# A change to a kernel

A Trainium2 kernel in Tile for eight cores. Each change is traced through the code before it is run; then its result is given, and at the end why.

## The inputs

From the reference program:

~~~python
D_MODEL = 1024
BATCH = 1
SEQ = 512
DEPTH = 1
HEAD_DIM = 64
DILATED_GROUPS = ((128, 1), (512, 4), (2048, 16))
N_DIL = len(DILATED_GROUPS)
HEADS_PER_GROUP = 8
N_ATTN_HEADS = N_DIL * HEADS_PER_GROUP
ATTN_WIDTH = N_ATTN_HEADS * HEAD_DIM
ATTN_OUT_WIDTH = HEADS_PER_GROUP * HEAD_DIM
ATTN_BLOCK = 128
N_REL_BUCKETS = 32
REL_MAX_DISTANCE = 2048
D_INNER = 2 * D_MODEL
SSM_HEAD_DIM = 64
N_SSM_HEADS = D_INNER // SSM_HEAD_DIM
N_SSM_GROUPS = 4
HEADS_PER_SSM_GROUP = N_SSM_HEADS // N_SSM_GROUPS
D_STATE = 128
CONV_WIDTH = 4
SSD_CHUNK = 128
XBC_WIDTH = D_INNER + 2 * N_SSM_GROUPS * D_STATE
N_BRANCHES = 2
D_FF = -(-8 * D_MODEL // (3 * 256)) * 256
IN_PROJ_WIDTH = 3 * ATTN_WIDTH + D_INNER + XBC_WIDTH + N_SSM_HEADS + N_BRANCHES * D_MODEL
EPS = 1e-6
kernel_name = "hybrid_dilated_attn_ssd_gated_block"
_drawn_inputs = setup_float32
def setup_float32(seed: int = 0) -> dict:
    key = jax.random.key(0)
    ks = jax.random.split(key, 20)
    f32 = jnp.float32
    nrm = lambda k, shape, scale: jax.random.normal(k, shape, f32) * scale
    dt0 = jnp.exp(jax.random.uniform(ks[5], (DEPTH, N_SSM_HEADS), f32, math.log(1e-3), math.log(1e-1)))
    return {
        "x": nrm(ks[0], (BATCH, SEQ, D_MODEL), 1.0),
        "norm1_w": 1.0 + nrm(ks[1], (DEPTH, D_MODEL), 0.02),
        "w_in": nrm(ks[2], (DEPTH, D_MODEL, IN_PROJ_WIDTH), D_MODEL ** -0.5),
        "conv_w": nrm(ks[3], (DEPTH, CONV_WIDTH, XBC_WIDTH), CONV_WIDTH ** -0.5),
        "conv_b": nrm(ks[4], (DEPTH, XBC_WIDTH), 0.02),
        "dt_bias": dt0 + jnp.log(-jnp.expm1(-dt0)),
        "a_log": jnp.log(jax.random.uniform(ks[6], (DEPTH, N_SSM_HEADS), f32, 1.0, 16.0)),
        "d_skip": 1.0 + nrm(ks[7], (DEPTH, N_SSM_HEADS), 0.1),
        "ssm_norm_w": 1.0 + nrm(ks[8], (DEPTH, D_INNER), 0.02),
        "w_attn_branch": nrm(ks[9], (DEPTH, ATTN_OUT_WIDTH, D_MODEL), ATTN_OUT_WIDTH ** -0.5),
        "w_ssm_branch": nrm(ks[10], (DEPTH, D_INNER, D_MODEL), D_INNER ** -0.5),
        "w_out": nrm(ks[11], (DEPTH, D_MODEL, D_MODEL), D_MODEL ** -0.5),
        "norm2_w": 1.0 + nrm(ks[12], (DEPTH, D_MODEL), 0.02),
        "w_ffn_in": nrm(ks[13], (DEPTH, D_MODEL, 2 * D_FF), D_MODEL ** -0.5),
        "w_ffn_out": nrm(ks[14], (DEPTH, D_FF, D_MODEL), D_FF ** -0.5),
        "rel_bias": nrm(ks[15], (N_REL_BUCKETS, N_ATTN_HEADS), 0.5),
        "final_norm_w": 1.0 + nrm(ks[16], (D_MODEL,), 0.02),
    }
def setup_float32(seed=0):
    import zlib
    import numpy as np
    out = dict(_drawn_inputs(seed))
    spreads = {}
    factors = {'norm1_w': 3.174,
     'conv_b': 3.836,
     'ssm_norm_w': 5.367,
     'norm2_w': 4.333,
     'final_norm_w': 23.35,
     'd_skip': 41.698}
    for name, (base, spread) in spreads.items():
        noise = np.random.default_rng([zlib.crc32(name.encode()), seed]).standard_normal(out[name].shape)
        drawn = base * np.exp(spread * noise) if base else spread * noise
        out[name] = __import__('jax').numpy.asarray(drawn.astype(out[name].dtype))
    for name, factor in factors.items():
        out[name] = (out[name] * factor).astype(out[name].dtype)
    return out
def setup_inputs():
    return {k: jnp.asarray(v).astype(jnp.bfloat16) for k, v in setup_float32(0).items()}
~~~

## The kernel

This version passes the check below. Lines that stand in the diff are not repeated here, as marked.

~~~python
import numpy as np
import ml_dtypes
import concourse.bass as bass
from concourse import mybir
BF = mybir.dt.bfloat16
F32 = mybir.dt.float32
ACT = mybir.ActivationFunctionType
ALU = mybir.AluOpType
AX = mybir.AxisListType
EPS = 1e-6
ALL = ("core_a", "core_b", "hbm")
NEG = -1e30
def input_shard_spec():
    return {
        "w_attn_branch": (None, None, ALL),
        "w_ssm_branch": (None, None, ALL),
        "w_out": (None, None, ALL),
        "w_ffn_out": (None, None, ALL),
    }
def _bucket(d):
    d = np.asarray(d)
    df = np.maximum(d, 1).astype(np.float32)
    large = 16 + (np.log(df / np.float32(16)) / np.float32(np.log(2048 / 16)) * np.float32(16)).astype(np.int32)
    large = np.minimum(large, 31)
    return np.where(d < 16, d, large)
EW = 640
def _consts():
    i = np.arange(128)
    ident = (i[:, None] == i[None, :])
    flip = (i[:, None] + i[None, :] == 127)
    tri = (i[:, None] <= i[None, :])
    strict = (i[:, None] > i[None, :])
    ones = np.ones((128, 128))
    c = np.concatenate([ident, flip, tri, strict, ones], axis=1).astype(np.float32)
    oh = np.zeros((33, 3, EW), np.float32)
    s = 511 - np.arange(EW)
    for g, (window, dil) in enumerate(((128, 1), (512, 4), (2048, 16))):
        ok = (s >= 0) & (s % dil == 0) & (s <= window)
        b = _bucket(np.clip(s, 0, None))
        oh[b[ok], g, np.nonzero(ok)[0]] = 1.0
        oh[32, g, ~ok] = 1.0
    return c.astype(ml_dtypes.bfloat16), oh.reshape(33, 3 * EW).astype(ml_dtypes.bfloat16)
def kernel(tc, ins, outs):
    nc = tc.nc
    G8 = [list(range(8))]
    cst_np, oh_np = _consts()
    cst_d = nc.inline_tensor(cst_np, name="kc_cst")
    oh_d = nc.inline_tensor(oh_np, name="kc_oh")
    escr = nc.dram_tensor("kc_escr", [3, EW], BF)
    pid = nc.sync.partition_id()
    grp = pid // 2
    x = ins["x"]
    w_in = ins["w_in"]
    out = outs[0]
    wk = w_in[0, :, :].rearrange("(k p) c -> p k c", p=128)
    OQ, OK_, OV, OZ, OX, ODT, OG = 0, 1536, 3072, 4608, 6656, 9728, 9760
    from contextlib import ExitStack
    es = ExitStack()
    with es:
        es.enter_context(nc.allow_non_contiguous_dma(reason="parameter columns"))
        es.enter_context(nc.allow_low_precision(reason="bf16 operands"))
        P1 = es.enter_context(tc.sbuf_pool(name="p1", bufs=1))
        PS = es.enter_context(tc.psum_pool(name="ps", bufs=1))
        esA = ExitStack()
        PA = esA.enter_context(tc.sbuf_pool(name="pa", bufs=1))
        WA = esA.enter_context(tc.sbuf_pool(name="wa2", bufs=2))
        W2 = esA.enter_context(tc.sbuf_pool(name="w2", bufs=2))
        def sa(shape, dt, name, tag=None):
            return PA.tile(shape, dt, name=name, tag=tag or name)
        def sb(shape, dt, name):
            return P1.tile(shape, dt, name=name)
        def big(name, shape=(128, 512), dt=F32):
            return PS.tile(list(shape), dt, name=name, tag="big", bufs=5)
        def sm(name, shape=(128, 512), dt=F32):
            return PS.tile(list(shape), dt, name=name, tag="sm", bufs=3)
# ... lines 76 to 82 stand in the diff
        nc.vector.memset(wrm[:], 0.0)
        for t in range(4):
# ... lines 85 to 123 stand in the diff
        nhalf = sb([128, 4], F32, "nhalf")
        nc.gpsimd.memset(nhalf[:], -0.5)
        def rsqrt(dst, src_ap, n):
            nc.gpsimd.tensor_tensor(out=dst, in0=src_ap, in1=nhalf[:, 0:n], op=ALU.pow)
        ysnd = [sb([128, 258], BF, f"ysnd{t}") for t in range(4)]
        ybuf = [sb([128, 8, 258], BF, f"ybuf{t}") for t in range(4)]
        asnd = [sb([64, 128], BF, f"asnd{t}") for t in range(4)]
        abuf = [sb([64, 8, 128], BF, f"abuf{t}") for t in range(4)]
        msnd = [sb([128, 128], BF, f"msnd{t}") for t in range(4)]
# ... lines 133 to 144 stand in the diff
        sems = list(cc.sems)
        def allgather(dst, src):
# ... lines 147 to 155 stand in the diff
        pw = big("pw")
# ... lines 157 to 163 stand in the diff
            junk = W2.tile([128, 1024], BF, name="junk", tag="ot")
            if t < 3:
                nc.scalar.activation(out=junk[:], in_=x_sb[t][:], func=ACT.Square, accum_out=ssq[:, t:t + 1])
            else:
                nc.vector.tensor_tensor_reduce(out=junk[:], in0=x_sb[t][:], in1=x_sb[t][:], scale=1.0, scalar=0.0,
# ... lines 169 to 181 stand in the diff
        rs = sb([128, 4], F32, "rs")
        ms = sb([128, 4], F32, "ms")
        nc.vector.tensor_scalar(out=ms[:], in0=ssq[:], scalar1=4.0 / 1024, scalar2=4 * EPS, op0=ALU.mult, op1=ALU.add)
# ... lines 185 to 194 stand in the diff
            wm = wxs if m < 2 else wbc
            ps = big("psp")
# ... lines 197 to 214 stand in the diff
        dgl4 = W2.tile([128, 4, 128], BF, name="dgl4", tag="sg")
        for t in range(4):
            ts_ = slice(t * 128, (t + 1) * 128)
            dgh = dgh4[:, t, :]
            nc.scalar.activation(out=dgh, in_=ident, func=ACT.Copy, scale=rs[:, t:t + 1])
            dgl = dgl4[:, t, :]
            nc.vector.scalar_tensor_tensor(out=dgl, in0=ident, scalar=rs[:, t:t + 1], in1=dgh, op0=ALU.mult, op1=ALU.subtract)
        ps1 = proj_conv(1)
        for t in range(4):
            ts_ = slice(t * 128, (t + 1) * 128)
# ... lines 225 to 244 stand in the diff
        zs = [sa([128, 256], BF, f"zs{c}") for c in range(4)]
        dtr = sb([128, 4, 4], F32, "dtr")
        for c in range(4):
            ps = big("pst")
            for k in range(8):
                nc.tensor.matmul(ps[:, 0:452], xT[:, k, c * 128:(c + 1) * 128], wt[:, k, 0:452], start=(k == 0), stop=(k == 7))
            nc.vector.scalar_tensor_tensor(out=dtr[:, c, :], in0=ps[:, 192:196], scalar=rs[:, c:c + 1], in1=hpf[:, 0, :], op0=ALU.mult, op1=ALU.add)
            zt = WA.tile([128, 256], F32, name="zt")
            nc.scalar.activation(out=zt[:], in_=ps[:, 196:452], func=ACT.Tanh, scale=hr[:, c:c + 1])
            nc.vector.scalar_tensor_tensor(out=zs[c][:], in0=zt[:], scalar=1.0, in1=ps[:, 196:452], op0=ALU.add, op1=ALU.mult)
            nc.scalar.activation(out=vt[c][:], in_=ps[:, 0:192], func=ACT.Copy, scale=rs[:, c:c + 1])
        dtf = dtr[:].rearrange("p c h -> p (c h)")
        nabs = sb([128, 16], F32, "nabs")
        nc.vector.scalar_tensor_tensor(out=nabs[:], in0=dtf, scalar=-1.0, in1=dtf, op0=ALU.mult, op1=ALU.min)
        ex = sb([128, 20], F32, "ex")
        nc.scalar.activation(out=ex[:, 16:20], in_=hpf[:, 1, :], func=ACT.Exp)
        nc.scalar.activation(out=ex[:, 0:16], in_=nabs[:], func=ACT.Exp)
        nega = ex[:, 16:20]
        lnv = sb([128, 16], F32, "lnv")
        nc.scalar.activation(out=lnv[:], in_=ex[:, 0:16], func=ACT.Ln, bias=1.0)
        dt = sb([128, 4, 4], F32, "dt")
        nc.vector.scalar_tensor_tensor(out=dt[:].rearrange("p c h -> p (c h)"), in0=dtf, scalar=0.0, in1=lnv[:], op0=ALU.max, op1=ALU.add)
        dta = sb([128, 16], BF, "dta")
        nc.vector.scalar_tensor_tensor(out=dta[:].rearrange("p (c h) -> p c h", h=4), in0=dt[:], scalar=-1.0,
                                       in1=nega.unsqueeze(1).to_broadcast([128, 4, 4]), op0=ALU.mult, op1=ALU.mult)
        dec = sb([128, 3, 4, 4], F32, "dec")
        mva = sa([128, 4, 4, 128], BF, "mva", tag="wxs")
        mv = [mva[:, c, :, :] for c in range(4)]
        for c in range(4):
            (nc.vector if c == 0 else nc.gpsimd).tensor_tensor(
                out=mv[c], in0=tri.unsqueeze(1).to_broadcast([128, 4, 128]),
                in1=dta[:, 4 * c:4 * c + 4].unsqueeze(2).to_broadcast([128, 4, 128]), op=ALU.mult)
        dD = sa([128, 2, 128], BF, "dD")
        for h in range(4):
            t_, o_ = h // 2, 64 * (h % 2)
            nc.gpsimd.tensor_scalar(out=dD[:, t_, o_:o_ + 64], in0=ident[:, o_:o_ + 64], scalar1=hpf[:, 2, h:h + 1], scalar2=None, op0=ALU.mult)
        wg = sa([128, 8, 256], BF, "wg")
        for j in range(2):
            nc.sync.dma_start(out=wg[:, :, 128 * j:128 * j + 128], in_=wk[:, :, bass.ds(pid * 128 + (OG + 1024 * j), 128)])
        nwo = sb([128, 2], BF, "nwo")
        nc.sync.dma_start(out=nwo[:], in_=ins["ssm_norm_w"][0, bass.ds(pid * 256, 256)].rearrange("(p k) -> p k", k=2))
        w2o = sb([128, 1], BF, "w2o")
        nc.sync.dma_start(out=w2o[:], in_=ins["norm2_w"][0, bass.ds(pid * 128, 128)].rearrange("(p k) -> p k", k=1))
        ws = sb([128, 16, 128], BF, "ws")
        nc.sync.dma_start(out=ws[:].rearrange("p (s k) c -> p s k c", k=2), in_=ins["w_ssm_branch"][0, :, :].rearrange("(s p k) c -> p s k c", p=128, k=2))
        wa = sb([64, 8, 128], BF, "wa")
        nc.sync.dma_start(out=wa[:], in_=ins["w_attn_branch"][0, :, :].rearrange("(s p) c -> p s c", p=64))
        wo = sb([128, 8, 128], BF, "wo")
        nc.sync.dma_start(out=wo[:], in_=ins["w_out"][0, :, :].rearrange("(s p) c -> p s c", p=128))
        xo = sb([128, 4, 128], BF, "xo")
        nc.sync.dma_start(out=xo[:], in_=x[0, :, :].rearrange("(t p) c -> p t c", p=128)[:, :, bass.ds(pid * 128, 128)])
        wf = sb([128, 8, 704], BF, "wf")
# ... lines 297 to 303 stand in the diff
        fwo = sb([128, 128], BF, "fwo")
        nc.sync.dma_start(out=fwo[:], in_=ins["final_norm_w"][bass.ds(pid * 128, 128)].unsqueeze(0).to_broadcast([128, 128]))
        nwf = sb([128, 2], F32, "nwf")
        nc.gpsimd.tensor_copy(out=nwf[:], in_=nwo[:])
        w2f = sb([128, 1], F32, "w2f")
# ... lines 309 to 315 stand in the diff
            if i == 0:
                nc.vector.scalar_tensor_tensor(out=qT[0][:], in0=ps[:], scalar=0.125, in1=rb[:], op0=ALU.mult, op1=ALU.mult)
# ... lines 318 to 335 stand in the diff
        def s1(c):
            cs = slice(c * 128, (c + 1) * 128)
            pss = big("pseg")
            nc.tensor.matmul(pss[:], strict, mv[c].rearrange("p h i -> p (h i)"), start=True, stop=True)
            L = WA.tile([128, 4, 128], BF, name="L")
            nc.scalar.activation(out=L[:].rearrange("p h i -> p (h i)"), in_=pss[:], func=ACT.Exp)
            pst = sm("ptr", (128, 384), BF)
# ... lines 343 to 362 stand in the diff
            cs = slice(c * 128, (c + 1) * 128)
            bt, xdt, xw, M = S1[c]
            st_prev = states[-1]
            if c < 3:
                psn = sm("pstate")
                nc.tensor.matmul(psn[:, 0:256], bt[:], xw[:].rearrange("p h d -> p (h d)"), start=True, stop=True)
                st = WA.tile([128, 256], BF, name="st")
                if c == 0:
                    nc.vector.tensor_copy(out=st[:], in_=psn[:, 0:256])
                else:
                    std = WA.tile([128, 4, 64], F32, name="std")
                    nc.gpsimd.tensor_tensor(out=std[:], in0=st_prev[:].rearrange("p (h d) -> p h d", h=4),
                                            in1=dec[:, 2, c, :].unsqueeze(2).to_broadcast([128, 4, 64]), op=ALU.mult)
                    nc.vector.tensor_tensor(out=st[:], in0=psn[:, 0:256], in1=std[:].rearrange("p h d -> p (h d)"), op=ALU.add)
                states.append(st)
            psy = big("py")
            nc.tensor.matmul(psy[:, 0:128], xc[0][:, cs], dD[:, 0, :], start=True, stop=False)
            nc.tensor.matmul(psy[:, 128:256], xc[1][:, cs], dD[:, 1, :], start=False, stop=False)
            for h in range(4):
                nc.tensor.matmul(psy[:, 64 * h:64 * h + 64], M[:, h, :], xdt[:, h, :], start=False, stop=(h == 3 and c == 0))
            if c > 0:
                nc.tensor.matmul(psy[:, 256:512], CT[:, cs], st_prev[:], start=False, stop=True)
            yg = WA.tile([128, 256], BF, name="yg")
            if c > 0:
                tmp = WA.tile([128, 4, 64], F32, name="ytmp")
                nc.vector.tensor_tensor(out=tmp[:], in0=psy[:, 256:512].rearrange("p (h d) -> p h d", h=4),
                                        in1=dec[:, 0, c, :].unsqueeze(2).to_broadcast([128, 4, 64]), op=ALU.mult)
                nc.vector.tensor_tensor(out=tmp[:].rearrange("p h d -> p (h d)"), in0=psy[:, 0:256], in1=tmp[:].rearrange("p h d -> p (h d)"), op=ALU.add)
# ... lines 391 to 400 stand in the diff
            psT = sm("pyt", (128, 256), BF)
# ... lines 402 to 409 stand in the diff
            lo0 = max(0, 128 * (c - 1))
            widths = [128 * (c + 1) - lo0, 128 * (c + 1), 128 * (c + 1)]
            P = P2[:, c % 2, :]
            groups = [[0, 2], [1]] if c < 2 else [[0], [1], [2]]
            ng = len(groups)
            mx = WA.tile([128, 3], F32, name="mx")
            banks = []
            for b, gs in enumerate(groups):
                ps = big("pS")
                o = 0
                for g in gs:
                    if g < 2:
                        q_, k_, pr = qT[0], kT[0], slice(64 * g, 64 * g + 64)
                    else:
                        q_, k_, pr = qT[1], kT[1], slice(0, 64)
                    lo = lo0 if g == 0 else 0
                    w = widths[g]
                    hx = lo + 128 * (3 - c)
                    nc.tensor.matmul(ps[:, o:o + w], flip, HK[g][:, hx:hx + w], start=True, stop=False)
                    nc.tensor.matmul(ps[:, o:o + w], q_[pr, cs], k_[pr, lo:lo + w], start=False, stop=True)
                    o += w
                nc.vector.tensor_reduce(out=mx[:, b:b + 1], in_=ps[:, 0:o], axis=AX.X, op=ALU.max)
                banks.append((ps, o))
            nm = WA.tile([128, 1], F32, name="nm")
            nc.vector.tensor_reduce(out=nm[:], in_=mx[:, 0:ng], axis=AX.X, op=ALU.max, negate=True)
            den = WA.tile([128, 3], F32, name="den")
            off = 0
            for b, (ps, o) in enumerate(banks):
                nc.scalar.activation(out=P[:, off:off + o], in_=ps[:, 0:o], func=ACT.Exp, bias=nm[:, 0:1], accum_out=den[:, b:b + 1])
                off += o
            blocks = []
            off = 0
            for g in [g for gs in groups for g in gs]:
                lo = lo0 if g == 0 else 0
                for b in range(widths[g] // 128):
# ... lines 445 to 456 stand in the diff
            for b0 in range(0, nb, 4):
                b1 = min(nb, b0 + 4)
                pp = sm("pPT", (128, 512), BF)
                for i in range(b0, b1):
                    nc.tensor.transpose(pp[:, (i - b0) * 128:(i - b0 + 1) * 128], P[:, blocks[i][2]:blocks[i][2] + 128], ident)
                if b0 % 8 == 4:
                    nc.vector.tensor_copy(out=PT[:, b0 * 128:b1 * 128], in_=pp[:, 0:(b1 - b0) * 128])
# ... lines 464 to 470 stand in the diff
            for i, (g, kb, _) in enumerate(blocks):
                nc.tensor.matmul(pso[:, 0:64], PT[:, i * 128:(i + 1) * 128], vt[kb][:, 64 * g:64 * g + 64], start=(i == 0), stop=(i == nb - 1))
            o_ = WA.tile([128, 64], BF, name="o_")
            nc.scalar.activation(out=o_[:], in_=pso[:, 0:64], func=ACT.Copy, scale=rden[:])
            AT[c] = o_
        def a4(c):
            pat = sm("paT", (64, 128), BF)
            nc.tensor.transpose(pat[:], AT[c][:], ident)
            nc.vector.tensor_copy(out=asnd[c][:], in_=pat[:])
            allgather(abuf[c], asnd[c])
        def gates(c):
            ps = big("psg")
            for k in range(8):
                nc.tensor.matmul(ps[:, 0:256], xT[:, k, c * 128:(c + 1) * 128], wg[:, k, :], start=(k == 0), stop=(k == 7))
            nc.scalar.activation(out=gt[c], in_=ps[:, 0:256], func=ACT.Tanh, scale=hr[:, c:c + 1])
        MS, MT_, HT_, UT_ = {}, {}, {}, {}
        h1a = sa([128, 4, 128], F32, "h1a", tag="oh")
# ... lines 488 to 494 stand in the diff
            nc.vector.tensor_scalar(out=gm2[:], in0=gm[:], scalar1=1.0 / 512, scalar2=EPS, op0=ALU.mult, op1=ALU.add)
            gr = W2.tile([128, 4], F32, name="gr")
            rsqrt(gr[:], gm2[:], 4)
            psS = big("pSS")
            for g in range(4):
# ... lines 500 to 505 stand in the diff
                nc.vector.scalar_tensor_tensor(out=S[:], in0=psS[:, g * 128:(g + 1) * 128], scalar=gr[:, g:g + 1], in1=S[:], op0=ALU.mult, op1=ALU.add)
            nc.vector.scalar_tensor_tensor(out=S[:], in0=gt[t][:, 128:256], scalar=1.0, in1=S[:], op0=ALU.add, op1=ALU.mult)
            MS[t] = S
        def mA(t):
            S = MS[t]
            psA = sm("pA")
            for s in range(8):
                nc.tensor.matmul(psA[:, 0:128], abuf[t][:, s, :], wa[:, s, :], start=(s == 0), stop=(s == 7))
            A = W2.tile([128, 128], F32, name="A")
            nc.vector.scalar_tensor_tensor(out=A[:], in0=gt[t][:, 0:128], scalar=1.0, in1=psA[:, 0:128], op0=ALU.add, op1=ALU.mult)
            mg = W2.tile([128, 128], BF, name="mg")
            nc.vector.tensor_tensor(out=mg[:], in0=A[:], in1=S[:], op=ALU.add)
            MT_[t] = mg
        def mT(t):
            pm = sm("pmT", (128, 128), BF)
            nc.tensor.transpose(pm[:], MT_[t][:], ident)
            nc.scalar.mul(out=msnd[t][:], in_=pm[:], mul=0.5)
            allgather(mbuf[t], msnd[t])
        def hH(t):
            ph = sm("pH")
            for s in range(8):
                nc.tensor.matmul(ph[:, 0:128], mbuf[t][:, s, :], wo[:, s, :], start=(s == 0), stop=(s == 7))
# ... lines 528 to 537 stand in the diff
            nc.tensor.transpose(pm[:], HT_[t][:], ident)
            nc.scalar.activation(out=hsnd[t][:, 0:128], in_=pm[:], func=ACT.Copy, scale=w2f[:])
            allgather(hbuf[t], hsnd[t])
# ... lines 541 to 547 stand in the diff
            rsqrt(r2[:], sq2[:], 1)
            r22 = W2.tile([128, 1], F32, name="r22")
            nc.vector.scalar_tensor_tensor(out=r22[:], in0=r2[:], scalar=2.0, in1=r2[:], op0=ALU.mult, op1=ALU.mult)
            pgt = big("pfg")
            pup = big("pfu")
            for s in range(8):
                nc.tensor.matmul(pgt[:, 0:352], hbt[:, s, 0:128], wf[:, s, 0:352], start=(s == 0), stop=(s == 7))
            for s in range(8):
                nc.tensor.matmul(pup[:, 0:352], hbt[:, s, 0:128], wf[:, s, 352:704], start=(s == 0), stop=(s == 7))
# ... lines 557 to 590 stand in the diff
            rsqrt(r3[:], sq2[:], 1)
# ... lines 592 to 605 stand in the diff
~~~

## The check

Each version is built for the chip and then run in the instruction-level simulator with its race detector on. The run must end, and the outputs must be finite and agree with the reference within bounds. A version can fail by a data race, a semaphore race, a deadlock, NaN or inf, wrong values, a read of memory that it has not written, or a refusal by the build. The simulator fills memory that was never written with NaN and refuses most reads of bytes that still belong to an earlier tile. Tile gives a tile its slot at its first write; tiles of one tag take their slots in the order in which the code first writes them, while other ready work may be reordered; a deadlock over slots is found when the kernel is built. The race detector takes semaphore waits and drains, with what follows from them, as order. Queue order serves between TensorE's matmuls and transposes, except in the row-tile case below; on another engine it does not order a compute instruction's write after an earlier compute instruction's read, whatever the distance. It also counts as data races, when nothing orders them, two engines on one PSUM bank and 32-partition quadrant, reads included; two matmuls from different row tiles of one tiling mode into one bank and quadrant; and two Pool instructions in which different Q7 cores both read or both write the same 16 partitions, the cores being counted from each operand's start partition. A wait on an engine's compute instruction covers its earlier compute instructions. Most reads of SBUF or PSUM bytes last written under another tensor's name are refused, padding included.

## Change 1, to the kernel above

~~~diff
--- before.py
+++ after.py
@@ -76,7 +76,8 @@
         x_sb = [sa([128, 1024], BF, f"x{t}") for t in range(4)]
         idt = sb([128, 128], BF, "idt")
         ident = idt[:]
-        w1 = sb([128, 8], BF, "w1")
+        w1r = sb([8, 128], BF, "w1r")
+        cvr = sb([20, 128], BF, "cvr")
         cst = sb([128, 512], BF, "cst")
         flip, tri, strict, ones = [cst[:, i * 128:(i + 1) * 128] for i in range(4)]
         wrm = sb([128, 512], BF, "wrm")
@@ -85,39 +86,34 @@
             nc.sync.dma_start(out=x_sb[t][:], in_=x[0, t * 128:(t + 1) * 128, :])
             if t == 0:
                 nc.scalar.dma_start(out=idt[:], in_=cst_d[:, 0:128])
-                nc.scalar.dma_start(out=w1[:], in_=ins["norm1_w"][0, :].rearrange("(k p) -> p k", p=128))
+                nc.scalar.dma_start(out=w1r[:], in_=ins["norm1_w"][0, :].rearrange("(k p) -> k p", p=128))
         nc.scalar.dma_start(out=cst[:], in_=cst_d[:, 128:640])
         wxs = sa([128, 8, 256], BF, "wxs")
         wbc = sa([128, 8, 256], BF, "wbc")
         for h in range(2):
             ks = slice(4 * h, 4 * h + 4)
             nc.sync.dma_start(out=wxs[:, ks, :], in_=wk[:, ks, bass.ds(pid * 256 + OX, 256)])
-        nc.sync.dma_start(out=wbc[:, :, 0:128], in_=wk[:, :, bass.ds(grp * 128 + (OX + 2048), 128)])
-        cw = sb([128, 4, 4], BF, "cw")
-        cb = sb([128, 4], BF, "cb")
         cwd = ins["conv_w"]
         cbd = ins["conv_b"]
         for m in range(4):
-            if m < 2:
-                off = pid * 256 + 128 * m
-            else:
-                off = grp * 128 + (2048 + 512 * (m - 2))
-            nc.sync.dma_start(out=cw[:, m, :], in_=cwd[0, :, bass.ds(off, 128)].rearrange("t p -> p t"))
-            nc.sync.dma_start(out=cb[:, m:m + 1], in_=cbd[0:1, bass.ds(off, 128)].rearrange("o p -> p o"))
-        nc.sync.dma_start(out=wbc[:, :, 128:256], in_=wk[:, :, bass.ds(grp * 128 + (OX + 2560), 128)])
+            off = pid * 256 + 128 * m if m < 2 else grp * 128 + (2048 + 512 * (m - 2))
+            nc.sync.dma_start(out=cvr[4 * m:4 * m + 4, :], in_=cwd[0, :, bass.ds(off, 128)])
+            nc.sync.dma_start(out=cvr[16 + m:17 + m, :], in_=cbd[0:1, bass.ds(off, 128)])
         oh = sa([33, 3, EW], BF, "oh")
         nc.scalar.dma_start(out=oh[:], in_=oh_d[:, :].rearrange("b (g m) -> b g m", g=3))
         relc = sb([33, 3], BF, "relc")
         nc.vector.memset(relc[:], NEG)
-        nc.sync.dma_start(out=relc[0:32, :], in_=ins["rel_bias"][:, :].rearrange("b (g h) -> b g h", g=3)[:, :, bass.ds(pid, 1)])
         wt = sa([128, 8, 456], BF, "wt")
         for g in range(3):
             nc.sync.dma_start(out=wt[:, :, 64 * g:64 * g + 64], in_=wk[:, :, bass.ds(pid * 64 + (OV + 512 * g), 64)])
         nc.sync.dma_start(out=wt[:, :, 192:196], in_=wk[:, :, bass.ds(pid * 4 + ODT, 4)])
         nc.sync.dma_start(out=wt[:, :, 196:452], in_=wk[:, :, bass.ds(pid * 256 + OZ, 256)])
+        for j in range(2):
+            nc.sync.dma_start(out=wbc[:, :, 128 * j:128 * j + 128], in_=wk[:, :, bass.ds(grp * 128 + (OX + 2048 + 512 * j), 128)])
         hp = sb([128, 3, 4], BF, "hp")
         for i, nm in enumerate(("dt_bias", "a_log", "d_skip")):
             nc.sync.dma_start(out=hp[:, i, :], in_=ins[nm][0:1, bass.ds(pid * 4, 4)].to_broadcast([128, 4]))
+        nc.sync.dma_start(out=relc[0:32, :], in_=ins["rel_bias"][:, :].rearrange("b (g h) -> b g h", g=3)[:, :, bass.ds(pid, 1)])
         wqk = sa([128, 8, 384], BF, "wqk")
         for b, base in enumerate((OQ, OQ + 512, OK_, OK_ + 512, OQ + 1024, OK_ + 1024)):
             nc.sync.dma_start(out=wqk[:, :, 64 * b:64 * b + 64], in_=wk[:, :, bass.ds(pid * 64 + base, 64)])
@@ -133,12 +129,14 @@
         mbuf = [sb([128, 8, 128], BF, f"mbuf{t}") for t in range(4)]
         hsnd = [sb([128, 130], BF, f"hsnd{t}") for t in range(4)]
         hbuf = [sb([128, 8, 130], BF, f"hbuf{t}") for t in range(4)]
-        usnd = [sb([128, 384], BF, f"usnd{t}") for t in range(4)]
-        ubuf = [sb([128, 8, 384], BF, f"ubuf{t}") for t in range(4)]
+        usnd = [sb([118, 384], BF, f"usnd{t}") for t in range(4)]
+        ubuf = [sb([118, 8, 384], BF, f"ubuf{t}") for t in range(4)]
         osnd = [sb([128, 130], BF, f"osnd{t}") for t in range(4)]
         obuf = [sb([128, 8, 130], BF, f"obuf{t}") for t in range(4)]
         for t in range(4):
-            nc.gpsimd.memset(usnd[t][96:128, :], 0.0)
+            nc.gpsimd.memset(ysnd[t][:, 256:258], 0.0)
+            nc.gpsimd.memset(hsnd[t][:, 128:130], 0.0)
+            nc.gpsimd.memset(osnd[t][:, 128:130], 0.0)
         cc = es.enter_context(tc.collective(
             replica_groups=G8, sems=24,
             shared_outs=[b[:] for b in (*ybuf, *abuf, *mbuf, *hbuf, *ubuf, *obuf)]))
@@ -147,9 +145,6 @@
             s = sems.pop(0)
             n = cc.remote_dma_broadcast_einops(dst[:], src[:], remote_sem=s, repeat="R p f -> S p R f")
             cc.wait_inc(s, n, acquire=[dst[:]])
-        def put_sum(dst, s_):
-            nc.vector.tensor_copy(out=dst[:, 0:1], in_=s_[:])
-            nc.vector.tensor_tensor(out=dst[:, 1:2], in0=s_[:], in1=dst[:, 0:1], op=ALU.subtract)
         ENG = mybir.EngineType
         man = ExitStack()
         man.enter_context(tc.manual_schedule(engines={ENG.PE}))
@@ -157,7 +152,9 @@
         for i in range(9):
             nc.tensor.matmul(pw[:], wrm[:, 0:128], wrm[:], start=True, stop=True)
         w1f = sb([128, 8], F32, "w1f")
-        nc.vector.tensor_copy(out=w1f[:], in_=w1[:])
+        pw1 = sm("pw1", (128, 8), BF)
+        nc.tensor.transpose(pw1[:], w1r[:], ident[0:8, 0:8])
+        nc.scalar.copy(out=w1f[:], in_=pw1[:])
         xT = sa([128, 8, 512], BF, "xT")
         ssq = sb([128, 4], F32, "ssq")
         def square(t):
@@ -169,13 +166,15 @@
                                                op0=ALU.mult, op1=ALU.add, accum_out=ssq[:, t:t + 1])
         for t in range(4):
             ts_ = slice(t * 128, (t + 1) * 128)
-            pt_ = big("pxT", (128, 1024), BF)
+            pt_ = big("pxT", (128, 768), BF)
+            pu_ = sm("pxU", (128, 256), BF)
             for k in range(8):
-                nc.tensor.transpose(pt_[:, k * 128:(k + 1) * 128], x_sb[t][:, k * 128:(k + 1) * 128], ident)
+                d_ = pt_[:, k * 128:(k + 1) * 128] if k < 6 else pu_[:, (k - 6) * 128:(k - 5) * 128]
+                nc.tensor.transpose(d_, x_sb[t][:, k * 128:(k + 1) * 128], ident)
             nc.vector.tensor_tensor(out=xT[:, 0:6, ts_], in0=pt_[:, 0:768].rearrange("p (k c) -> p k c", k=6),
                                     in1=w1f[:, 0:6].unsqueeze(2).to_broadcast([128, 6, 128]), op=ALU.mult)
             for k in range(6, 8):
-                nc.scalar.activation(out=xT[:, k, ts_], in_=pt_[:, k * 128:(k + 1) * 128], func=ACT.Copy, scale=w1f[:, k:k + 1])
+                nc.scalar.activation(out=xT[:, k, ts_], in_=pu_[:, (k - 6) * 128:(k - 5) * 128], func=ACT.Copy, scale=w1f[:, k:k + 1])
         for t in range(4):
             square(t)
         hr = sb([128, 4], F32, "hr")
@@ -185,10 +184,10 @@
         rsqrt(hr[:], ms[:], 4)
         nc.vector.tensor_scalar(out=rs[:], in0=hr[:], scalar1=2.0, scalar2=None, op0=ALU.mult)
         rb = sa([128, 512], F32, "rb")
-        cwf = sb([128, 4, 4], F32, "cwf")
-        nc.vector.tensor_scalar(out=cwf[:], in0=cw[:], scalar1=0.5, scalar2=None, op0=ALU.mult)
-        cbf = sb([128, 4], F32, "cbf")
-        nc.vector.tensor_scalar(out=cbf[:], in0=cb[:], scalar1=0.5, scalar2=None, op0=ALU.mult)
+        cwf = sb([128, 20], F32, "cwf")
+        pcv = sm("pcv", (128, 20), BF)
+        nc.tensor.transpose(pcv[:], cvr[:], ident[0:20, 0:20])
+        nc.scalar.mul(out=cwf[:], in_=pcv[:], mul=0.5)
         xc = [sa([128, 512], BF, f"xc{m}") for m in range(4)]
         BT, CT = xc[2], xc[3]
         def proj_conv(m):
@@ -197,18 +196,18 @@
             for k in range(8):
                 nc.tensor.matmul(ps[:], wm[:, k, (m % 2) * 128:(m % 2) * 128 + 128], xT[:, k, :], start=(k == 0), stop=(k == 7))
             return ps
-        def conv(m, ps):
+        def conv(m, ps, eng):
             xr = WA.tile([128, 516], BF, name="xr")
-            nc.vector.memset(xr[:, 0:3], 0.0)
+            nc.gpsimd.memset(xr[:, 0:3], 0.0)
             nc.vector.tensor_tensor(out=xr[:, 3:515], in0=ps[:], in1=rb[:], op=ALU.mult)
             acc = sa([128, 512], F32, f"cacc{m}", tag=f"x{m % 2}")
-            nc.scalar.activation(out=acc[:], in_=xr[:, 0:512], func=ACT.Identity, scale=cwf[:, m, 0:1], bias=cbf[:, m:m + 1])
+            nc.scalar.activation(out=acc[:], in_=xr[:, 0:512], func=ACT.Identity, scale=cwf[:, 4 * m:4 * m + 1], bias=cwf[:, 16 + m:17 + m])
             for j in range(1, 4):
-                nc.vector.scalar_tensor_tensor(out=acc[:], in0=xr[:, j:j + 512], scalar=cwf[:, m, j:j + 1], in1=acc[:],
-                                               op0=ALU.mult, op1=ALU.add)
+                eng.scalar_tensor_tensor(out=acc[:], in0=xr[:, j:j + 512], scalar=cwf[:, 4 * m + j:4 * m + j + 1], in1=acc[:],
+                                         op0=ALU.mult, op1=ALU.add)
             th = sa([128, 512], F32, f"cth{m}", tag=f"x{2 + m % 2}")
             nc.scalar.activation(out=th[:], in_=acc[:], func=ACT.Tanh)
-            nc.vector.scalar_tensor_tensor(out=xc[m][:], in0=th[:], scalar=1.0, in1=acc[:], op0=ALU.add, op1=ALU.mult)
+            eng.scalar_tensor_tensor(out=xc[m][:], in0=th[:], scalar=1.0, in1=acc[:], op0=ALU.add, op1=ALU.mult)
         ps0 = proj_conv(0)
         prb = sm("prb")
         dgh4 = W2.tile([128, 4, 128], BF, name="dgh4", tag="sg")
@@ -225,20 +224,8 @@
             nc.tensor.matmul(prb[:, ts_], ones, dgh4[:, t, :], start=True, stop=False)
             nc.tensor.matmul(prb[:, ts_], ones, dgl4[:, t, :], start=False, stop=True)
         nc.scalar.copy(out=rb[:], in_=prb[:])
-        conv(0, ps0)
-        conv(1, ps1)
-        conv(2, proj_conv(2))
-        conv(3, proj_conv(3))
-        esb = sa([1, 3, EW], BF, "esb")
-        for g in range(3):
-            for h0, hn in ((0, 512), (512, EW - 512)):
-                pe_ = sm("pe")
-                nc.tensor.matmul(pe_[0:1, 0:hn], relc[:, g:g + 1], oh[:, g, h0:h0 + hn], start=True, stop=True)
-                nc.scalar.copy(out=esb[:, g, h0:h0 + hn], in_=pe_[0:1, 0:hn])
-        nc.scalar.dma_start(out=escr[:, :].unsqueeze(0), in_=esb[:])
-        hka = sa([128, 3, 512], BF, "hka", tag="wbc")
-        HK = [hka[:, g, :] for g in range(3)]
-        nc.scalar.dma_start(out=hka[:], in_=bass.AP(escr, 0, [[1, 128], [EW, 3], [1, 512]]))
+        conv(0, ps0, nc.vector)
+        conv(1, ps1, nc.vector)
         hpf = sb([128, 3, 4], F32, "hpf")
         nc.vector.tensor_copy(out=hpf[:], in_=hp[:])
         vt = [sa([128, 192], BF, f"v{c}") for c in range(4)]
@@ -297,7 +284,8 @@
         fk = ins["w_ffn_in"][0, :, :].rearrange("(k p) c -> p k c", p=128)
         for j in range(2):
             nc.sync.dma_start(out=wf[:, :, 352 * j:352 * j + 352], in_=fk[:, :, bass.ds(pid * 352 + 2816 * j, 352)])
-        wd = sb([128, 8, 3, 128], BF, "wd")
+        wd = sb([118, 8, 3, 128], BF, "wd")
+        nc.gpsimd.memset(wd[96:118, :, 1:3, :], 0.0)
         fo = ins["w_ffn_out"][0, :, :].rearrange("(s r) c -> s r c", s=8)
         nc.sync.dma_start(out=wd[0:117, :, :, :], in_=fo[:, 0:351, :].rearrange("s (r k) c -> r s k c", k=3))
         nc.sync.dma_start(out=wd[117:118, :, 0, :], in_=fo[:, 351:352, :].rearrange("s r c -> r s c"))
@@ -309,7 +297,7 @@
         nc.gpsimd.tensor_copy(out=w2f[:], in_=w2o[:])
         qT = [sa([128, 512], BF, f"qT{i}") for i in range(2)]
         kT = [sa([128, 512], BF, f"kT{i}") for i in range(2)]
-        for i in range(3):
+        def qk(i):
             ps = big("psq")
             for k in range(8):
                 nc.tensor.matmul(ps[:], wqk[:, k, 128 * i:128 * i + 128], xT[:, k, :], start=(k == 0), stop=(k == 7))
@@ -318,18 +306,35 @@
             elif i == 1:
                 nc.vector.tensor_tensor(out=kT[0][:], in0=ps[:], in1=rb[:], op=ALU.mult)
             else:
+                nc.vector.tensor_tensor(out=kT[1][0:64, :], in0=ps[64:128, :], in1=rb[64:128, :], op=ALU.mult)
                 nc.vector.scalar_tensor_tensor(out=qT[1][0:64, :], in0=ps[0:64, :], scalar=0.125, in1=rb[0:64, :], op0=ALU.mult, op1=ALU.mult)
-                k2 = W2.tile([128, 512], BF, name="k2", tag="u")
-                nc.vector.tensor_tensor(out=k2[64:128, :], in0=ps[64:128, :], in1=rb[64:128, :], op=ALU.mult)
-                nc.scalar.copy(out=kT[1][0:64, :], in_=k2[64:128, :])
+        conv(2, proj_conv(2), nc.vector)
+        c3 = proj_conv(3)
         psd = sm("psd")
         nc.tensor.matmul(psd[:, 0:16], tri, dta[:], start=True, stop=True)
         nc.tensor.matmul(psd[:, 16:32], strict, dta[:], start=True, stop=True)
         nc.tensor.matmul(psd[:, 32:48], ones, dta[:], start=True, stop=True)
         nc.scalar.activation(out=dec[:].rearrange("p a c h -> p (a c h)"), in_=psd[:, 0:48], func=ACT.Exp)
+        conv(3, c3, nc.vector)
+        qk(0)
+        pe_ = sm("pe")
+        for g in range(3):
+            for b in range(5):
+                nc.tensor.matmul(pe_[:, 5 * g + b:5 * g + b + 1], oh[:, g, b * 128:(b + 1) * 128], relc[:, g:g + 1], start=True, stop=True)
+        ecol = sb([128, 15], BF, "ecol")
+        nc.scalar.copy(out=ecol[:], in_=pe_[:, 0:15])
+        pet = sm("pet", (15, 128), BF)
+        nc.tensor.transpose(pet[:], ecol[:], ident)
+        erow = sb([15, 128], BF, "erow")
+        nc.scalar.copy(out=erow[:], in_=pet[:])
+        nc.scalar.dma_start(out=escr[:, :].rearrange("g (b p) -> (g b) p", p=128), in_=erow[:])
+        hka = sa([128, 3, 512], BF, "hka")
+        HK = [hka[:, g, :] for g in range(3)]
+        nc.scalar.dma_start(out=hka[:], in_=bass.AP(escr, 0, [[1, 128], [EW, 3], [1, 512]]))
+        qk(1)
         P2 = sa([128, 2, 1280], BF, "P2", tag="wt")
         PT2 = sa([128, 2, 1280], BF, "PT2", tag="wqk")
-        gta = sa([128, 4, 256], F32, "gta", tag="esb")
+        gta = sa([128, 4, 256], F32, "gta", tag="wbc")
         gt = [gta[:, c, :] for c in range(4)]
         S1, AT = {}, {}
         states = [None]
@@ -343,20 +348,20 @@
             nc.tensor.transpose(pst[:, 0:128], xc[0][:, cs], ident)
             nc.tensor.transpose(pst[:, 128:256], xc[1][:, cs], ident)
             nc.tensor.transpose(pst[:, 256:384], BT[:, cs], ident)
-            bt = WA.tile([128, 128], BF, name="btok")
-            nc.scalar.copy(out=bt[:], in_=pst[:, 256:384])
-            xdt = WA.tile([128, 4, 64], BF, name="xdt")
+            xdt = WA.tile([128, 4, 64], BF, name="xdt", bufs=3)
             nc.vector.tensor_tensor(out=xdt[:], in0=pst[:, 0:256].rearrange("p (h d) -> p h d", h=4),
                                     in1=dt[:, c, :].unsqueeze(2).to_broadcast([128, 4, 64]), op=ALU.mult)
+            bt = WA.tile([128, 128], BF, name="btok", bufs=3)
+            nc.scalar.copy(out=bt[:], in_=pst[:, 256:384])
             psc = sm("pcb")
             nc.tensor.matmul(psc[:, 0:128], BT[:, cs], CT[:, cs], start=True, stop=True)
             cbm = WA.tile([128, 128], BF, name="cbm")
             nc.vector.tensor_tensor(out=cbm[:], in0=psc[:, 0:128], in1=tri, op=ALU.mult)
             xw = None
             if c < 3:
-                xw = WA.tile([128, 4, 64], BF, name="xw")
+                xw = WA.tile([128, 4, 64], BF, name="xw", bufs=3)
                 nc.gpsimd.tensor_tensor(out=xw[:], in0=xdt[:], in1=dec[:, 1, c, :].unsqueeze(2).to_broadcast([128, 4, 64]), op=ALU.mult)
-            M = WA.tile([128, 4, 128], BF, name="M")
+            M = WA.tile([128, 4, 128], BF, name="M", bufs=3)
             nc.vector.tensor_tensor(out=M[:], in0=L[:], in1=cbm[:].unsqueeze(1).to_broadcast([128, 4, 128]), op=ALU.mult)
             S1[c] = (bt, xdt, xw, M)
         def s2(c):
@@ -391,10 +396,8 @@
                 nc.vector.scalar_tensor_tensor(out=yg[:], in0=tmp[:].rearrange("p h d -> p (h d)"), scalar=hr[:, c:c + 1], in1=zs[c][:], op0=ALU.mult, op1=ALU.mult)
             else:
                 nc.vector.scalar_tensor_tensor(out=yg[:], in0=psy[:, 0:256], scalar=hr[:, c:c + 1], in1=zs[c][:], op0=ALU.mult, op1=ALU.mult)
-            yss = WA.tile([128, 1], F32, name="yss")
-            junk2 = WA.tile([128, 256], BF, name="junk2")
-            nc.scalar.activation(out=junk2[:], in_=yg[:], func=ACT.Square, accum_out=yss[:])
-            put_sum(ysnd[c][:, 256:258], yss)
+            junk2 = WA.tile([128, 256], BF, name="junk2", bufs=1)
+            nc.scalar.activation(out=junk2[:], in_=yg[:], func=ACT.Square, accum_out=ysnd[c][:, 256:257])
             S1[c] = yg
         def s3(c):
             yg = S1[c]
@@ -402,8 +405,8 @@
             yv = yg[:].rearrange("p (q k) -> p k q", k=2)
             for k in range(2):
                 nc.tensor.transpose(psT[:, k * 128:(k + 1) * 128], yv[:, k, :], ident)
-            nc.scalar.activation(out=ysnd[c][:, 0:128], in_=psT[:, 0:128], func=ACT.Copy, scale=nwf[:, 0:1])
-            nc.vector.tensor_scalar(out=ysnd[c][:, 128:256], in0=psT[:, 128:256], scalar1=nwf[:, 1:2], scalar2=None, op0=ALU.mult)
+            for k in range(2):
+                nc.scalar.activation(out=ysnd[c][:, k * 128:(k + 1) * 128], in_=psT[:, k * 128:(k + 1) * 128], func=ACT.Copy, scale=nwf[:, k:k + 1])
             allgather(ybuf[c], ysnd[c])
         def a1(c):
             cs = slice(c * 128, (c + 1) * 128)
@@ -445,12 +448,9 @@
                     blocks.append((g, lo // 128 + b, off + 128 * b))
                 off += widths[g]
             rden = WA.tile([128, 1], F32, name="rden")
-            dsum = WA.tile([128, 1], F32, name="dsum")
-            nc.vector.tensor_reduce(out=dsum[:], in_=den[:, 0:ng], axis=AX.X, op=ALU.add)
-            nc.vector.reciprocal(out=rden[:], in_=dsum[:])
-            AT[c] = (blocks, rden)
+            AT[c] = (blocks, den, ng)
         def a2(c):
-            blocks, rden = AT[c]
+            blocks = AT[c][0]
             P = P2[:, c % 2, :]
             PT = PT2[:, c % 2, :]
             nb = len(blocks)
@@ -464,7 +464,11 @@
                 else:
                     nc.scalar.copy(out=PT[:, b0 * 128:b1 * 128], in_=pp[:, 0:(b1 - b0) * 128])
         def a3(c):
-            blocks, rden = AT[c]
+            blocks, den, ng = AT[c]
+            dsum = WA.tile([128, 1], F32, name="dsum")
+            nc.vector.tensor_reduce(out=dsum[:], in_=den[:, 0:ng], axis=AX.X, op=ALU.add)
+            rden = WA.tile([128, 1], F32, name="rden")
+            nc.vector.reciprocal(out=rden[:], in_=dsum[:])
             PT = PT2[:, c % 2, :]
             nb = len(blocks)
             pso = sm("pO")
@@ -488,7 +492,7 @@
         h1 = [h1a[:, t, :] for t in range(4)]
         def mS(t):
             yb = ybuf[t]
-            ssq_ = yb[:, :, 256:258].rearrange("p (g two) o -> p g two o", two=2)
+            ssq_ = yb[:, :, 256:257].rearrange("p (g two) o -> p g two o", two=2)
             gm = W2.tile([128, 4], F32, name="gm")
             nc.vector.tensor_reduce(out=gm[:], in_=ssq_, axis=AX.XY, op=ALU.add)
             gm2 = W2.tile([128, 4], F32, name="gm2")
@@ -500,6 +504,9 @@
                 for i in range(4):
                     s, kk = 2 * g + i // 2, i % 2
                     nc.tensor.matmul(psS[:, g * 128:(g + 1) * 128], yb[:, s, kk * 128:(kk + 1) * 128], ws[:, 2 * s + kk, :], start=(i == 0), stop=(i == 3))
+            MS[t] = (gr, psS)
+        def mE(t):
+            gr, psS = MS[t]
             S = W2.tile([128, 128], F32, name="S")
             nc.vector.tensor_scalar(out=S[:], in0=psS[:, 0:128], scalar1=gr[:, 0:1], scalar2=None, op0=ALU.mult)
             for g in range(1, 4):
@@ -528,10 +535,8 @@
             hb = W2.tile([128, 128], BF, name="hb")
             nc.vector.tensor_tensor(out=hb[:], in0=ph[:, 0:128], in1=xo[:, t, :], op=ALU.add)
             nc.vector.tensor_tensor(out=h1[t], in0=ph[:, 0:128], in1=xo[:, t, :], op=ALU.add)
-            hss = W2.tile([128, 1], F32, name="hss")
-            junk3 = W2.tile([128, 128], BF, name="junk3")
-            nc.scalar.activation(out=junk3[:], in_=h1[t], func=ACT.Square, accum_out=hss[:])
-            put_sum(hsnd[t][:, 128:130], hss)
+            junk3 = W2.tile([128, 128], BF, name="junk3", bufs=1)
+            nc.scalar.activation(out=junk3[:], in_=h1[t], func=ACT.Square, accum_out=hsnd[t][:, 128:129])
             HT_[t] = hb
         def hT(t):
             pm = sm("phT", (128, 128), BF)
@@ -541,7 +546,7 @@
         def fF(t):
             hbt = hbuf[t]
             sq = W2.tile([128, 1], F32, name="sq")
-            nc.vector.tensor_reduce(out=sq[:], in_=hbt[:, :, 128:130], axis=AX.XY, op=ALU.add)
+            nc.vector.tensor_reduce(out=sq[:], in_=hbt[:, :, 128:129], axis=AX.XY, op=ALU.add)
             sq2 = W2.tile([128, 1], F32, name="sq2")
             nc.vector.tensor_scalar(out=sq2[:], in0=sq[:], scalar1=4.0 / 1024, scalar2=4 * EPS, op0=ALU.mult, op1=ALU.add)
             r2 = W2.tile([128, 1], F32, name="r2")
@@ -557,34 +562,32 @@
             sg = W2.tile([128, 352], F32, name="sg", tag="sg")
             nc.scalar.activation(out=sg[:], in_=pgt[:, 0:352], func=ACT.Tanh, scale=r2[:])
             nc.vector.scalar_tensor_tensor(out=sg[:], in0=sg[:], scalar=1.0, in1=pgt[:, 0:352], op0=ALU.add, op1=ALU.mult)
-            u = W2.tile([128, 352], BF, name="u", tag="u")
-            nc.vector.scalar_tensor_tensor(out=u[:], in0=pup[:, 0:352], scalar=r22[:], in1=sg[:], op0=ALU.mult, op1=ALU.mult)
+            u = W2.tile([128, 354], BF, name="u", tag="u")
+            nc.gpsimd.memset(u[:, 352:354], 0.0)
+            nc.vector.scalar_tensor_tensor(out=u[:, 0:352], in0=pup[:, 0:352], scalar=r22[:], in1=sg[:], op0=ALU.mult, op1=ALU.mult)
             UT_[t] = u
         def uT(t):
             u = UT_[t]
-            pu = sm("puT", (128, 384), BF)
-            for kk, n in ((0, 118), (1, 117), (2, 117)):
-                nc.tensor.transpose(pu[0:n, kk * 128:(kk + 1) * 128], u[:, kk:kk + 3 * (n - 1) + 1:3], ident)
-            nc.scalar.copy(out=usnd[t][0:118, 0:128], in_=pu[0:118, 0:128])
-            nc.vector.tensor_copy(out=usnd[t][0:117, 128:384], in_=pu[0:117, 128:384])
+            pu = sm("puT", (118, 384), BF)
+            for kk in range(3):
+                nc.tensor.transpose(pu[:, kk * 128:(kk + 1) * 128], u[:, kk::3], ident)
+            nc.vector.tensor_copy(out=usnd[t][:], in_=pu[:])
             allgather(ubuf[t], usnd[t])
         def oO(t):
             po = sm("pOut")
             for s in range(8):
-                for kk, n in ((0, 118), (1, 117), (2, 117)):
-                    nc.tensor.matmul(po[:, 0:128], ubuf[t][0:n, s, kk * 128:(kk + 1) * 128], wd[0:n, s, kk, :],
+                for kk in range(3):
+                    nc.tensor.matmul(po[:, 0:128], ubuf[t][:, s, kk * 128:(kk + 1) * 128], wd[:, s, kk, :],
                                      start=(s == 0 and kk == 0), stop=(s == 7 and kk == 2))
             o2 = W2.tile([128, 128], F32, name="o2")
             nc.vector.tensor_tensor(out=o2[:], in0=po[:, 0:128], in1=h1[t], op=ALU.add)
-            oss = W2.tile([128, 1], F32, name="oss")
-            junk4 = W2.tile([128, 128], BF, name="junk4")
-            nc.scalar.activation(out=junk4[:], in_=o2[:], func=ACT.Square, accum_out=oss[:])
+            junk4 = W2.tile([128, 128], BF, name="junk4", bufs=1)
+            nc.scalar.activation(out=junk4[:], in_=o2[:], func=ACT.Square, accum_out=osnd[t][:, 128:129])
             nc.vector.tensor_tensor(out=osnd[t][:, 0:128], in0=o2[:], in1=fwo[:], op=ALU.mult)
-            put_sum(osnd[t][:, 128:130], oss)
             allgather(obuf[t], osnd[t])
         def fin(t):
             sq = W2.tile([128, 1], F32, name="sq3")
-            nc.vector.tensor_reduce(out=sq[:], in_=obuf[t][:, :, 128:130], axis=AX.XY, op=ALU.add)
+            nc.vector.tensor_reduce(out=sq[:], in_=obuf[t][:, :, 128:129], axis=AX.XY, op=ALU.add)
             sq2 = W2.tile([128, 1], F32, name="sq4")
             nc.vector.tensor_scalar(out=sq2[:], in0=sq[:], scalar1=1.0 / 1024, scalar2=EPS, op0=ALU.mult, op1=ALU.add)
             r3 = W2.tile([128, 1], F32, name="r3")
@@ -592,14 +595,17 @@
             ot = W2.tile([128, 8, 128], BF, name="ot", tag="ot")
             nc.vector.tensor_scalar(out=ot[:], in0=obuf[t][:, :, 0:128], scalar1=r3[:], scalar2=None, op0=ALU.mult)
             nc.sync.dma_start(out=out[0, t * 128:(t + 1) * 128, :], in_=ot[:].rearrange("p s c -> p (s c)"))
-        def run(plan):
+        fns = dict(qk=qk, s1=s1, s2=s2, s3=s3, a1=a1, a2=a2, a3=a3, a4=a4, g=gates, mS=mS, mE=mE, mA=mA, mT=mT, hH=hH, hT=hT,
+                   fF=fF, uT=uT, oO=oO, fin=fin)
+        plan = """
+            s1:0 qk:2 a1:0 s1:1 s2:0 g:0 a1:1 a2:0 s1:2 s3:0 s2:1 a3:0 a2:1 a4:0 s3:1 a1:2 a3:1 s2:2 g:1 a4:1 mS:0 mE:0 s1:3
+            a2:2 s3:2 mA:0 a1:3 s2:3 a3:2 mT:0 g:2 mS:1 mE:1 a4:2 s3:3 a2:3 mA:1 hH:0 g:3 a3:3 mT:1 mS:2 mE:2 hT:0 a4:3 mA:2 hH:1
+            mS:3 mE:3 mT:2 hT:1 fF:0 mA:3 hH:2 mT:3 hT:2 fF:1 uT:0 hH:3 fF:2 hT:3 uT:1 oO:0 fF:3 uT:2 oO:1 fin:0 uT:3 oO:2 fin:1
+            oO:3 fin:2 fin:3
+        """
+        with tc.manual_schedule(engines={ENG.PE, ENG.Activation, ENG.DVE, ENG.Pool}):
             for item in plan.split():
                 f, i = item.split(":")
                 fns[f](int(i))
-        fns = dict(s1=s1, s2=s2, s3=s3, a1=a1, a2=a2, a3=a3, a4=a4, g=gates, mS=mS, mA=mA, mT=mT, hH=hH, hT=hT, fF=fF,
-                   uT=uT, oO=oO, fin=fin)
-        run("a1:0 s1:0 g:0 s2:0 a2:0 s1:1 a1:1 s3:0 a3:0 s2:1 g:1 a2:1 a4:0 s1:2 s3:1 a1:2 a3:1 s2:2 g:2 a2:2 a4:1 s1:3 s3:2 a1:3 a3:2 s2:3 "
-            "mS:0 a4:2 a2:3 mA:0 s3:3 g:3 a3:3 mS:1 mT:0 mA:1 a4:3 mS:2")
-        run("hH:0 mA:2 mT:1 mS:3 hT:0 mT:2 hH:1 mA:3 hT:1 fF:0 mT:3 hH:2 uT:0 hT:2 fF:1 hH:3 oO:0 uT:1 hT:3 fF:2 fin:0 oO:1 uT:2 fF:3 fin:1 oO:2 uT:3 fin:2 oO:3 fin:3")
         man.close()
         esA.close()
~~~

### Trace

1. Hunks in order.
- Head: `w1` becomes `w1r` [8,128]; `cvr` [20,128] is added.
- Loads: `cw`/`cb` become rows of `cvr`; the `wbc` and `relc` loads move later.
- Sends: `usnd`/`ubuf` shrink to 118 partitions; Pool memsets the last two columns of `ysnd`, `hsnd`, `osnd`.
- `put_sum` goes. `w1f` and `cwf` now come from PE transposes through `sm` banks.
- xT: blocks k 6 and 7 move to a `sm` bank.
- conv: takes an engine argument; conv 2 and 3 move down.
- Relative bias: rebuilt as columns, transposed, written to `escr`; `hka` gets its own tag, `gta` takes `wbc`.
- `wd` has 118 rows, part memset. `qk` becomes a function, and `k2` goes.
- s1 tiles get bufs=3; sums go to bf16; `mE` splits from `mS`; `u` becomes 354 wide; a new plan runs under manual order on four engines.

2. Parameter transposes. `nc.tensor.transpose(pw1[:], w1r[:], ident[0:8, 0:8])`: K=8, output [128,8] bf16, an even count, so the paired-slot rule for 2-byte transposes puts each value in place. `pcv` is [128,20], also even. Are all rows of `cvr` written? m=0 writes rows 0..3 and 16, m=1 rows 4..7 and 17, m=2 rows 8..11 and 18, m=3 rows 12..15 and 19: twenty rows. The readers use `cwf[:, 4 * m + j:...]` and `16 + m`, matching, and the 0.5 factor is kept by `nc.scalar.mul`. Closed.

3. xT split. `pt_` holds k 0..5 (1536 bytes) and is read by DVE; `pu_` holds k 6..7 (512 bytes) and is read by ACT. Indices `(k - 6) * 128` agree on write and read.

4. Bias columns. `pe_[:, 5 * g + b]` is `oh[:, g, b*128:...]` (33 x 128) against `relc[:, g:g+1]` (33 x 1). Fifteen one-matmul groups share a bank, each with start=True. Does a later start spoil an earlier column? The Trainium skill's PSUM page says the start clears written bits, not data, and no group accumulates further. Columns 0..14 are all written, and only 0:15 are read. Row 5g+b of `erow` lands at `escr` element 640g+128b by `"g (b p) -> (g b) p"`, since EW = 5*128. The `hka` read keeps its old address pattern. NEG is finite, and zero products add nothing. `relc[0:32]` is loaded after the memset of all rows, and that load still precedes the matmul in code, so Tile orders all three.

5. qk:2. `out=kT[1][0:64, :], in0=ps[64:128, :], in1=rb[64:128, :]`: one input in PSUM and one in SBUF, both starting at partition 64; the output starts at quadrant 0. The Vector page's rule on two SBUF inputs does not apply with one in SBUF, and a differing output quadrant only makes an instruction held. Readers take `slice(0, 64)` of `kT[1]` and `qT[1]`, so the unwritten upper halves are never touched.

6. Tag reuse. `gta` in `wbc`: the last `wbc` reader is `proj_conv(3)`, ahead of the plan, while `gta` starts at g:0. `PT2` in `wqk`: qk:2 is second in the plan, a2:0 eighth. `P2` in `wt`: the `pst` matmuls are long past. `h1a` in `oh`: the fifteen `pe_` matmuls precede hH:0.

7. Plan and slots. Is a slot ever wanted before its old holder's last reader in the manual order?
- `M`, `btok`, `xdt`, bufs=3: s1:3 needs the s1:0 tiles, and s2:0 is earlier.
- `den`, bufs=2: a1:2 follows a3:0; a1:3 follows a3:1.
- `yg`: s2:2 follows s3:0; s2:3 follows s3:1. `st` from s2:0 is last read in s2:1, before s2:2.
- `o_`: each a4 comes before the next a3 but one. P and PT halves: a1:2 follows a2:0, a2:2 follows a3:0, a1:3 follows a2:1, a2:3 follows a3:1.
- `u`: fF:2 follows uT:0, fF:3 follows uT:1. `S`, `mg`, `hb`: each consumed before two further writes.
- PSUM `big`: `psS` spans mS to mE, adjacent everywhere; a1 holds at most three of five banks.
- `sm`: each tile is consumed inside its own function.

The leftover `rden` tile in a1 is never written, so it takes no slot; a3 makes its own. No cycle is found.

8. Plan coverage. Every function but `qk` appears for 0..3. Gathers number 6 x 4 = 24 against `sems=24`, popped in one static order on all cores, with the send before the wait. Gates come before use: g:1 before mE:1, g:2 before mE:2, g:3 before mE:3. mA:3 follows a4:3, and mS:3 follows s3:3.

9. Sums. `accum_out=ysnd[c][:, 256:257]` is bf16; `allow_low_precision` is entered in `es`. Column 257 is zeroed by the memset, so the broadcast reads written bytes. Readers take only 256:257 (128:129 elsewhere). Is losing the low half too coarse? One bf16 rounding, about 0.2 to 0.4 per cent, is halved by the root and averaged over several cores: of the order of the bf16 outputs' own rounding.

10. FFN padding. `u[:, kk::3]` over 354 columns gives 118 each; kk=1 ends at 352 and kk=2 at 353, both zeroed by `nc.gpsimd.memset(u[:, 352:354], 0.0)`. `usnd[t]` is wholly written from `pu` (118 x 384). `wd[96:118, :, 1:3, :]` is zeroed, then rows 0..116 are loaded; row 117 keeps zeros in blocks 1 and 2 and gets block 0 by its own DMA. No matmul reads an unwritten byte. Pool cores: the memset starting at partition 96 writes partitions that Pool instructions starting at partition 0 write with other cores, so the pairs need an order; the passing version before has such a memset too, `usnd[t][96:128, :]`. The 118-partition broadcast goes through a helper whose limits are not printed; the Trainium skill does not say.

11. Space. Growth is small, but the total is near the limit, so bytes per partition, each tile padded to 32:
- P1: constants, staging rows and small loads 2912; send and receive buffers 83712; small columns, `ecol` and `erow` 1312; weights and `fwo` 26880. Sum 114816.
- PA: x 8192, wxs 4096, wbc 4096, oh 3840, wt 7296, wqk 6144, xT 8192, rb 2048, xc 4096, vt 1536, zs 2048, dD 512, wg 4096, qT and kT 4096, hka 3072. Sum 63360.
- WA: xr 2112, zt 2048, L 2048, xdt 1536, btok 768, cbm 512, xw 1536, M 3072, st 1024, std 2048, yg 1024, ytmp 2048, junk2 512, small 320, o_ 256. Sum 20864.
- W2: ot 4096, sg 2816, S, A and o2 3072, mg and hb 1024, junk3 and junk4 512, u 1472, small 640. Sum 13632.

Total 212672. The SBUF page gives about 208 KiB, about 212,800, so between 100 and 200 bytes remain. The previous version comes to 212480: the esb slot, the halved junk tiles and the smaller `u` tag nearly pay for `hka`, the third buffers and the new `w1r`, `cvr`, `ecol` and `erow`. It fits, narrowly.

12. Weighing. No certain fault is found. The remaining doubts are the narrow margin, the nested `manual_schedule` that names PE twice, and the 118-partition broadcast; all three would show as a refusal. The riskiest new access is the read of rows 117 in `ubuf` and `wd`, closed by the two memsets, `u[:, 352:354]` and `wd[96:118, :, 1:3, :]`. The forecast is a pass.

Verdict before the run: it passes the check (chance of passing: 77 in 100).

### Result

The version passed the check.

## Why change 1 passed

A near version read memory that it had not written, or went out of bounds:

~~~text
concourse.bass_interp.WorkerFailure: Worker process crashed during simulation: 3 (exit code 1), 4 (exit code 1), 6 (exit code 1)
Worker 3 raised RuntimeError: Attempt to read data for sbuf tensor ysnd0_166 (id: 23) accessed memory that's partially uninitialized
(The other workers' errors are in this exception's `raised`, and on stderr.)
~~~

From that version to this one:

~~~diff
--- before.py
+++ after.py
@@ -134,4 +134,8 @@
         osnd = [sb([128, 130], BF, f"osnd{t}") for t in range(4)]
         obuf = [sb([128, 8, 130], BF, f"obuf{t}") for t in range(4)]
+        for t in range(4):
+            nc.gpsimd.memset(ysnd[t][:, 256:258], 0.0)
+            nc.gpsimd.memset(hsnd[t][:, 128:130], 0.0)
+            nc.gpsimd.memset(osnd[t][:, 128:130], 0.0)
         cc = es.enter_context(tc.collective(
             replica_groups=G8, sems=24,
~~~

The place where this change could break is the second sum column. The removed `put_sum` wrote two columns of each `ysnd`, `hsnd` and `osnd` tile: `dst[:, 0:1]` and `dst[:, 1:2]`. Its replacements, such as `accum_out=ysnd[c][:, 256:257]`, write one. Nothing else in the main body fills column 257 of `ysnd` (or 129 of `hsnd` and `osnd`): `s3` writes 0:256 only. Yet `allgather` sends `src[:]`, the whole 258- or 130-column tile, so the send reads the orphaned column even though `mS`, `fF` and `fin` now reduce only 256:257 or 128:129.

What keeps it right is `nc.gpsimd.memset(ysnd[t][:, 256:258], 0.0)` with its two companions. They are first in code order; the later `accum_out` write overlaps column 256, and Tile orders the two.

The near version differs by exactly these memsets. Its message names `ysnd0_166` as "partially uninitialized"; the only reader of `ysnd[0]` in the code is its broadcast in `allgather`, the first send of the plan (s3:0). The rule, that most reads of unwritten bytes, this send's among them, are refused, comes from the checker and the message. No run shows `hsnd` or `osnd` failing alone. On a chip the stale column would be sent but never used, so the result there would likely be unchanged (not run).

The trace in hindsight. Step 9 decided it: "Column 257 is zeroed by the memset, so the broadcast reads written bytes."

Step 12 ranked another place, `ubuf` row 117, as riskiest and left this one out.

Step 11 holds: recounted from the printed shapes with each tile padded to 32 bytes, the four sums give 212672, narrowly under about 212,800, and the previous version gives 212480.

Step 7's "each a4 comes before the next a3 but one" holds: a4:0 precedes a3:2, a4:1 precedes a3:3.

The pass settles the space margin, the nested `manual_schedule` and the 118-partition broadcast. Step 10 rested on that helper's unseen limits, as it said.

To carry over. When a change narrows what is written into a buffer that is still sent whole, check that every remaining byte of the sent range has a writer, even bytes no receiver uses.
